# A change to a kernel

A Trainium2 kernel in Tile for eight cores. Each change is traced through the code before it is run; then its result is given, and at the end why.

## The inputs

From the reference program:

~~~python
D_MODEL = 1024
BATCH = 1
SEQ = 256
DEPTH = 2
DEC_BATCH = 1
DEC_SEQ = 1024
PAST_LEN = 256
GRID_W = 64
D_HYENA = 256
D_SCONV = 256
N_HEADS = 8
QK_NOPE = 64
QK_ROPE = 32
QK_DIM = QK_NOPE + QK_ROPE
V_DIM = 64
D_MLA = N_HEADS * V_DIM
D_MIX = D_HYENA + D_SCONV + D_MLA
Q_LORA = 256
KV_LORA = 128
ROPE_THETA = 10000.0
HY_EMB = 33
HY_BANDS = (HY_EMB - 1) // 2
HY_FF = 64
HY_FAST_DECAY = 0.3
HY_SLOW_DECAY = 1.5
HY_TARGET = 1e-2
HY_SHIFT = 0.05
D_FF = ((8 * D_MODEL) // 3 + 255) // 256 * 256
N_IN = 3 * D_HYENA + 3 * D_SCONV + Q_LORA + KV_LORA + QK_ROPE
EPS = 1e-6
Q_BLOCK = 128
kernel_name = 'hybrid_hyena_sconv_mla_diffusion_step'
~~~

The reference program's inputs, by name, type and shape, before any split over the cores:

~~~text
x_prompt: bfloat16 [1, 256, 1024]
x_sample: bfloat16 [1, 1024, 1024]
cache_ckv: bfloat16 [1, 2, 256, 128]
cache_kpe: bfloat16 [1, 2, 256, 32]
c: bfloat16 [1, 1024]
c_ctx: bfloat16 [1024]
w_mod: bfloat16 [2, 1024, 6144]
b_mod: bfloat16 [2, 6144]
g_norm1: bfloat16 [2, 1024]
w_in: bfloat16 [2, 1024, 1952]
hy_conv: bfloat16 [2, 3, 768]
hy_w1: bfloat16 [2, 33, 64]
hy_b1: bfloat16 [2, 64]
hy_freq: bfloat16 [2, 64]
hy_w2: bfloat16 [2, 64, 64]
hy_b2: bfloat16 [2, 64]
hy_w3: bfloat16 [2, 64, 512]
hy_bias: bfloat16 [2, 256]
sc_conv: bfloat16 [2, 3, 256]
g_q: bfloat16 [2, 256]
w_uq: bfloat16 [2, 256, 768]
g_kv: bfloat16 [2, 128]
w_ukv: bfloat16 [2, 128, 1024]
g_qh: bfloat16 [2, 96]
g_kh: bfloat16 [2, 96]
g_grp: bfloat16 [2, 1024]
w_out: bfloat16 [2, 1024, 1024]
g_norm2: bfloat16 [2, 1024]
w_ff_gate: bfloat16 [2, 1024, 2816]
w_ff_up: bfloat16 [2, 1024, 2816]
w_ff_down: bfloat16 [2, 2816, 1024]
~~~

## The kernel

This version passes the check below. Parts that the changes do not touch are left out, as marked.

~~~python
import math
import numpy as np
import ml_dtypes
import concourse.bass as bass
from concourse import mybir
F32 = mybir.dt.float32
BF = mybir.dt.bfloat16
HF = mybir.dt.float16
AF = mybir.ActivationFunctionType
ALU = mybir.AluOpType
AX = mybir.AxisListType
RG = [list(range(8))]
EPS = 1e-6
T = 160
# ... lines 15 to 42 left out
def rot_tabs(L):
    def tab(f):
# ... lines 45 to 47 left out
        st = np.concatenate([np.repeat(s[:, None], 32, 1), np.repeat(-c[:, None], 32, 1)], 1)
# ... lines 49 to 53 left out
def rope_tabs():
    L = 1024
# ... lines 56 to 61 left out
    st = np.stack([-s, s], 2).reshape(L, 32)
    return ct.astype(np.float32), st.astype(np.float32)
def kernel(tc, ins, outs):
    nc = tc.nc
    V, S, G, PE, SY = nc.vector, nc.scalar, nc.gpsimd, nc.tensor, nc.sync
# ... lines 67 to 94 left out
    with ExitStack() as es:
        cp = es.enter_context(tc.sbuf_pool(name="consts", bufs=1))
# ... lines 97 to 99 left out
        fp = fes.enter_context(tc.sbuf_pool(name="filt", bufs=1))
# ... lines 101 to 109 left out
        def bc(ap, shape):
            return ap.broadcast_to(shape)
# ... lines 112 to 115 left out
        def after(ins, other):
            tc.add_manual_dep(ins.ins, other.ins.name, mybir.DependencyInfo(mybir.DependencyClass.Sync, mybir.DependencyReason.DATA), reason="pacing")
# ... lines 118 to 126 left out
        SY.dma_start(out=crow[0:8, :], in_=ins["c"][0, :].rearrange("(a b) -> a b", b=128))
        SY.dma_start(out=crow[8:16, :], in_=ins["c_ctx"][:].rearrange("(a b) -> a b", b=128))
        ident = cp.tile([128, 128], BF, name="ident")
        G.dma_start(out=ident[:], in_=d_id[:, :])
        vrow = cp.tile([50, 128], BF, name="vrow")
        vrow2 = cp.tile([64, 128], BF, name="vrow2")
        def rows(ap):
            return ap.rearrange("l (a b) -> (l a) b", b=128)
        def load_wm(l, mid=None):
            ws = []
            for hh in range(2):
                w = fp.tile([128, 8, 384], BF, tag="wmod", name="wmod", bufs=2)
                bulk(w[:], ins["w_mod"][l][:, hh * 384:(hh + 1) * 384].rearrange("(k p) n -> p k n", p=128))
                ws.append(w)
                if mid is not None and hh == 0:
                    mid()
            return ws
        xin = fp.tile([128, 1024], BF, name="xin")
        xinp = fp.tile([32, 1024], BF, name="xinp")
        FL = {}
        def filter_loads_a():
            pr = FL["pr"] = fp.tile([128, 3], BF, name="prb")
            for i, nme in enumerate(("hy_b1", "hy_b2", "hy_freq")):
                S.dma_start(out=pr[:, i:i + 1], in_=ins[nme][:, :].rearrange("l (k o) -> (l k) o", o=1))
            w2b = FL["w2b"] = fp.tile([128, 64], BF, name="w2b")
            S.dma_start(out=w2b[:], in_=ins["hy_w2"][:, :, :].rearrange("l k c -> (l k) c"))
            zt = FL["zt"] = fp.tile([66, 1280], HF, name="zt")
            S.dma_start(out=zt[:], in_=d_z[:, :])
            w1 = FL["w1"] = fp.tile([66, 128], BF, name="w1b")
            for i in range(2):
                S.dma_start(out=w1[33 * i:33 * i + 33].rearrange("p (l c) -> p l c", l=2), in_=ins["hy_w1"][:, :, :].rearrange("l k c -> k l c"))
        def filter_loads_w():
            w3b = FL["w3b"] = fp.tile([128, 2, 32], BF, name="w3b")
            SY.dma_start(out=w3b[:], in_=ins["hy_w3"][:, :, :].rearrange("l k (h c) -> (l k) h c", h=2)[:, :, bass.ds(pid_sp * 32, 32)])
            win = FL["win"] = fp.tile([128, 10, 2, 32], F32, name="winw")
            SY.dma_start(out=win[:].rearrange("p k i c -> p (k i c)"), in_=d_win[bass.ds(pid_sp, 1)].rearrange("o p c -> (o p) c"))
            bia = FL["bia"] = fp.tile([128, 2, 32], BF, name="hbias")
            for l in range(2):
                SY.dma_start(out=bia[:, l], in_=ins["hy_bias"][l, :].partition_broadcast(128))
        def filter_loads_b():
            for i in range(2):
                SY.dma_start(out=csp[:, i], in_=d_csp[i].rearrange("(k p) f -> p k f", p=128))
                SY.dma_start(out=csrp[:, i, 0], in_=d_csrp[i])
        def later_loads():
            FL["rot"] = fp.tile([128, 5, 2, 128], F32, name="rot")
            for i in range(2):
                for a in range(0, 8, 4):
                    bulk(cs[:, i, a:a + 4], d_cs[i, a * 128:(a + 4) * 128].rearrange("(k p) f -> p k f", p=128), gate=GATE[0])
            bulk(FL["rot"][:], d_rot[:, :, :, :].rearrange("(k p) i b c -> p k i (b c)", p=128))
            for i in range(2):
                bulk(csr[:, i], d_csr[i].rearrange("(k p) f -> p k f", p=128))
        cs = cp.tile([128, 2, 8, 512], HF, name="cs")
        csp = cp.tile([128, 2, 2, 128], HF, name="csp")
        csr = cp.tile([128, 2, 4, 512], HF, name="csr")
        csrp = cp.tile([128, 2, 1, 128], HF, name="csrp")
        sgn = cp.tile([128, 1], F32, name="sgn")
        def load_win(l):
            wl = wi.tile([128, 8, 416], BF, tag="winl", name="winl", bufs=1)
            w = wi.tile([128, 8, 1536], BF, tag="win", name="win", bufs=1)
            src = ins["w_in"][l].rearrange("(k p) n -> p k n", p=128)
            def D(o, i):
                SY.dma_start(out=o, in_=i)
# ... lines 189 to 195 left out
        G.dma_start(out=vrow[32:44, :], in_=rows(ins["b_mod"][:, :]))
        G.dma_start(out=vrow[0:16, :], in_=rows(ins["g_norm1"][:, :]))
        G.dma_start(out=vrow[16:32, :], in_=rows(ins["g_norm2"][:, :]))
        G.dma_start(out=vrow[44:48, :], in_=rows(ins["g_q"][:, :]))
        G.dma_start(out=vrow[48:50, :], in_=ins["g_kv"][:, :])
        def load_x():
            SY.dma_start(out=xin[:], in_=ins["x_sample"][0])
            SY.dma_start(out=xinp[:], in_=ins["x_prompt"][0])
        WM0 = load_wm(0, load_x)
        SY.dma_start(out=sgn[:], in_=d_sgn[:, :])
        wl0 = wi.tile([128, 8, 416], BF, tag="winl", name="winl", bufs=1)
        w0 = wi.tile([128, 8, 1536], BF, tag="win", name="win", bufs=1)
# ... lines 208 to 213 stand in the diff
            SY.dma_start(out=uq[:], in_=ins["w_uq"][l].rearrange("(k p) n -> p k n", p=128))
            uqs.append(uq)
            w = cp.tile([128, 128], BF, name=f"ukv{l}")
            SY.dma_start(out=w[:], in_=ins["w_ukv"][l])
            wukv.append(w)
        gb = fp.tile([128, 2, 2, 96], BF, name="gqb")
        for l in range(2):
            SY.dma_start(out=gb[:, l, 0], in_=ins["g_qh"][l, :].partition_broadcast(128))
            SY.dma_start(out=gb[:, l, 1], in_=ins["g_kh"][l, :].partition_broadcast(128))
        mskt = cp.tile([128, 1], F32, name="mskt")
        SY.dma_start(out=mskt[:], in_=d_msk[bass.ds(pid_sp, 1)].rearrange("o p c -> (o p) c"))
        WIN0 = (wl0, w0)
# ... lines 226 to 229 left out
        csl = cp.tile([16, 128], HF, name="csl")
        S.activation(csl[:], crow[:], AF.Silu)
        ident16 = cp.tile([128, 128], HF, name="ident16")
        V.tensor_copy(ident16[:], ident[:])
        ors = cp.tile([128, 2], F32, name="ors")
        G.memset(ors[:], 1.0)
        orr = cp.tile([128, 2], F32, name="orr")
        ones = {}
        for n in (1024, 512, 256, 128):
            ones[n] = cp.tile([128, 128], BF, name=f"ones{n}")
            G.memset(ones[n][:], 1.0 / n)
        epst = {}
        for n in (1, 96, 128, 512):
            epst[n] = cp.tile([128, 1], F32, name=f"eps{n}")
            G.memset(epst[n][:], EPS * n)
        def table_log_exp():
            tc.keep_in_program_order(S.preload_act_table_set("natural_log_exp_and_others"))
# ... lines 247 to 250 left out
        G.memset(lat[:, 480:640], 0.0)
        gath = pp.tile([128, 10, LAT], HF, name="gath")
        G.memset(gath[:, 0, 672:704], 0.0)
        G.memset(gath[:, 9, 672:704], 0.0)
        zsend = pp.tile([128, 8, 64], HF, name="zsend")
        zrecv = pp.tile([128, 8, 64], HF, name="zrecv")
        ysend = pp.tile([128, 8, 64], HF, name="ysend")
        yrecv = pp.tile([128, 8, 64], HF, name="yrecv")
# ... lines 259 to 263 left out
        cT = cp.tile([128, 8, 2], HF, name="cT")
        vec = cp.tile([128, 114], F32, name="vec")
# ... lines 266 to 276 left out
        gat = cp.tile([128, 16], F32, name="gat")
        modp = cp.tile([128, 2, 12], F32, name="modp")
        modg = cp.tile([128, 2, 8, 12], F32, name="modg")
        mods, Ab = [None, None], [None, None]
        MODP = {}
        def mod_own(l, wm):
# ... lines 283 to 287 left out
            MODP[l] = V.tensor_tensor(out=modp[:, l, :].rearrange("p (m g) -> p m g", g=2), in0=pm[:, 0:12].rearrange("p (m g) -> p m g", g=2),
                            in1=bc(vec[:, 102 + 6 * l:108 + 6 * l].unsqueeze(2), [128, 6, 2]), op=ALU.add)
        def mod_gather(l):
            with tc.collective(replica_groups=RG, shared_outs=[modg[:, l]], sems=1) as cc:
                (rv,) = cc.sems
                inc = cc.remote_dma_broadcast_einops(modg[:, l], modp[:, l], remote_sem=rv, repeat="R p f -> S p R f")
                cc.wait_inc(rv, inc, acquire=[modg[:, l]])
# ... lines 295 to 297 left out
        def mod_put(l):
            md = cp.tile([128, 6, 8, 2], F32, name=f"mod{l}")
            GATE["mod", l] = V.tensor_copy(md[:].rearrange("p a b g -> p (a b g)"), modg[:, l].rearrange("p r f -> p (r f)"))
            ab = cp.tile([128, 2, 8, 2], F32, name=f"ab{l}")
            for i, (si, gi) in enumerate(((1, 0), (4, 16))):
                V.scalar_tensor_tensor(out=ab[:, i], in0=md[:, si], scalar=1.0,
                                       in1=bc(vec[:, gi + 8 * l:gi + 8 * l + 8].unsqueeze(2), [128, 8, 2]), op0=ALU.add, op1=ALU.mult)
            mods[l], Ab[l] = md, ab
        x = pp.tile([128, 8, T], F32, name="x")
        def squares_new():
            return wk.tile([128, 8, T], BF, tag="sq", name="sq", bufs=1)
        sq = squares_new()
        def norm_ms(sq):
# ... lines 311 to 313 left out
            rstd = wk.tile([128, T], F32, tag="rstd", name="rstd", bufs=2)
            rstd_of(rstd[:], ms[:, 0:T])
            return rstd
        def warm(n):
            p = P()
            for _ in range(n):
                PE.matmul(p[:, 0:128], ones[1024][:], ones[1024][:], start=True, stop=True)
        kfs = []
        def filt_mlp():
            w2f = fp.tile([128, 128], BF, name="w2f")
            prf = fp.tile([128, 3], F32, name="prf")
            G.memset(w2f[:], 0.0)
            V.tensor_copy(prf[:], FL["pr"][:])
            V.tensor_scalar(prf[:, 2:3], prf[:, 2:3], 1.0 / (2 * math.pi), None, ALU.mult)
            FL["w2f"], FL["prf"], FL["h"] = w2f, prf, FL["zt"]
            yield
            V.tensor_copy(w2f[0:64, 0:64], FL["w2b"][0:64])
            V.tensor_copy(w2f[64:128, 64:128], FL["w2b"][64:128])
            yield
        def filt_stage(st):
            MAGIC = 12582912.0
            prf, cur = FL["prf"], FL["h"]
            lw = FL["w2f"] if st else FL["w1"]
            u = fp.tile([128, 1280], F32, tag="fu", name="fu")
            n1 = fp.tile([128, 1280], F32, tag="fn", name="fn")
            hn = fp.tile([128, 1280], HF, tag="fh", name="fh", bufs=2)
            FL["h"] = hn
            ch = ((0, 512), (512, 1024), (1024, 1280))
# ... lines 342 to 348 stand in the diff
            for a, b in ch:
                V.tensor_tensor(out=u[:, a:b], in0=u[:, a:b], in1=n1[:, a:b], op=ALU.subtract)
            yield
            for a, b in ch:
                S.activation(hn[:, a:b], u[:, a:b], AF.Sin, scale=2 * math.pi * (1.0 - 1e-6))
        def filt_taps(l):
            hw = fp.tile([128, 10, 2, 32], F32, tag="hw", name="hw")
            q = slice(64 * l, 64 * l + 64)
            for a, n in ((0, 8), (8, 2)):
                p = P()
                for k in range(n):
# ... lines 360 to 368 stand in the diff
            ki = cp.tile([128, 5, 2, 2, 32], HF, name=f"ki{l}")
            for a, nj, f0, nf, mat in ((0, 8, 0, 4, cs), (8, 2, 4, 1, csp)):
                tmps = []
                for i in range(2):
                    p = P()
                    for f in range(nf):
                        for k in range(nj):
                            PE.matmul(p[:, f * 128:(f + 1) * 128], mat[:, i, k, f * 128:(f + 1) * 128], pm2[:, a + k].rearrange("p b c -> p (b c)"), start=(k == 0), stop=(k == nj - 1))
                        yield
                    t_ = fp.tile([128, 512], F32, tag="kt", name="kt", bufs=2)[:].rearrange("p (f c) -> p f c", f=4)
                    V.tensor_tensor(out=t_[:, 0:nf], in0=p[:, 0:nf * 128].rearrange("p (f c) -> p f c", c=128), in1=FL["rot"][:, f0:f0 + nf, i], op=ALU.mult)
                    tmps.append(t_)
                kk = fp.tile([128, 4, 2, 2, 32], F32, tag="kk", name="kk")
                V.tensor_tensor(out=kk[:, 0:nf].rearrange("p f b h c -> p f (b h c)"), in0=tmps[0][:, 0:nf], in1=tmps[1][:, 0:nf], op=ALU.add)
                for b in range(2):
                    V.scalar_tensor_tensor(out=kr[:, f0:f0 + nf, b], in0=bc(FL["bia"][:, l].unsqueeze(1), [128, nf, 32]), scalar=1.0 / (nf * 256), in1=kk[:, 0:nf, b, 0], op0=ALU.mult, op1=ALU.add)
                    for i in range(2):
                        G.tensor_scalar(ki[:, f0:f0 + nf, i, b], kk[:, 0:nf, b, 1], 1.0 if i != b else -1.0, None, ALU.mult)
            kfs.append((kr, ki))
        cr = cond_rows()
        next(cr)
        fm = filt_mlp()
        next(fm)
        st0 = filt_stage(0)
        next(st0)
        next(st0)
        next(cr)
        for _ in st0:
            pass
        warm(16)
        next(fm)
# ... lines 400 to 402 left out
            PE.transpose(pxp[:, k * 32:(k + 1) * 32], xinp[:, k * 128:(k + 1) * 128], ident[0:32, 0:32])
        V.tensor_copy(x[:, :, 0:128], pxs[:].rearrange("p (k t) -> p k t", k=8))
        V.tensor_copy(x[:, :, 128:160], pxp[:, 0:256].rearrange("p (k t) -> p k t", k=8))
        for q in range(2):
            S.activation(sq[:, 4 * q:4 * q + 4], x[:, 4 * q:4 * q + 4], AF.Square)
        for _ in mod_own(0, WM0):
            pass
        mod_put0 = mod_gather(0)
# ... lines 411 to 426 stand in the diff
        sx_ms = norm_ms(sq)
        warm(40)
        def norm_h(rstd, a, b, early=None):
            h = wk.tile([128, 8, T], HF, tag="h", name="h", bufs=1)
            xn = wk.tile([128, 8, T], HF, tag="xn", name="xn", bufs=1)
# ... lines 432 to 452 stand in the diff
            for t_ in range(8):
                g = gath[:, 1 + t_]
                o = (t_ % 4) * 96
                PE.matmul(kb[t_ // 4][:, o:o + 64], g[:, 320:448], wukv[l][:, 0:64], start=True, stop=True)
                PE.matmul(kb[t_ // 4][:, o + 64:o + 96], g[0:32, 480:608], ident[0:32, 0:32], start=True, stop=True)
            for t_ in range(8):
                g = gath[:, 1 + t_]
                for k in range(2):
# ... lines 461 to 465 left out
            AK = wk.tile([128, 768], F32, tag="mix", name="AK")[:].rearrange("p (t c) -> p t c", t=8)
            jk = wk.tile([128, 3, T], BF, tag="sql", name="jk")[:].rearrange("p a b -> p (a b)")[:, 0:384].rearrange("p (t c) -> p t c", t=4)
            rk = wk.tile([128, 8], F32, tag="qr1", name="rk")
            rq = wk.tile([128, 8], F32, tag="qr0", name="rq")
            for b in range(2):
                S.activation(AK[:, 4 * b:4 * b + 4], kv[b], AF.Square)
                V.tensor_reduce(rk[:, 4 * b:4 * b + 4], AK[:, 4 * b:4 * b + 4], AX.X, ALU.add)
            rstd_of(rk[:], rk[:], 96)
            return kv, qv, vb, AK, jk, rk, rq
        def project_in(l, rstd, WIN):
            wl, W = WIN
            if l == 0:
                h = norm_h(rstd, None, None, early=mod_put0)
            else:
                h = norm_h(rstd, Ab[l][:, 0], mods[l][:, 0])
# ... lines 481 to 490 left out
            if l == 0:
                next(st1)
            sql = wk.tile([128, 3, T], BF, tag="sql", name="sql")
            S.activation(sql[:].rearrange("p a b -> p (a b)"), pl[:, 0:480], AF.Square)
            msl = P()
            for i in range(2):
                PE.matmul(msl[:, 0:T], ones[256][:], sql[:, i], start=(i == 0), stop=(i == 1))
            PE.matmul(msl[:, T:2 * T], ones[128][:], sql[:, 2], start=True, stop=True)
            S.copy(lat[0:32, 480:640], pk[0:32, 0:T])
# ... lines 500 to 509 stand in the diff
                                       in1=rl[:, 0 if i < 2 else 1], op0=ALU.mult, op1=ALU.mult)
            with tc.collective(replica_groups=RG, shared_outs=[gath[:]], sems=1) as cc:
                (rv,) = cc.sems
                inc = cc.remote_dma_broadcast_einops(gath[:, 1:9, :], lat[:], remote_sem=rv, repeat="R p f -> S p R f")
# ... lines 514 to 534 stand in the diff
                    V.tensor_copy(bh[:, :, 0:2], gl[:, :, 1:4:2])
                    V.tensor_copy(bh[:, :, 2:4], gr_[:, :, 0:4:2])
                    banks = front_mm(l)
                p = P()
                for i in range(3):
                    t_ = 3 * g3 + i
                    for k in range(8):
                        PE.matmul(p[:, i * T:(i + 1) * T], W[:, k, t_ * 128:(t_ + 1) * 128], h[:, k, :], start=(k == 0), stop=(k == 7))
                pvw = p[:, 0:480].rearrange("p (a t) -> p a t", a=3)
                def evac(g3=g3, pvw=pvw):
                    S.copy(ub[:, 3 * g3:3 * g3 + 3, 1:129], pvw[:, :, 0:128])
                    V.tensor_copy(ub[:, 3 * g3:3 * g3 + 3, 131:163], pvw[:, :, 128:160])
                if g3 < 3:
# ... lines 548 to 559 left out
            return ub, edges, (*banks, evac)
        G.memset(zsend[:], 0.0)
        G.memset(ysend[:], 0.0)
        G.memset(osend[:], 0.0)
        G.memset(KT[96:128, :], 0.0)
        G.memset(KT[96:97, :], 1.0)
        G.memset(QT[96:128, :], 0.0)
        G.memset(VA[:, :, 64:65], 1.0)
        gqk, M1, M2 = [], [], []
        def gains():
            for l in range(2):
                gf = cp.tile([128, 2, 96], F32, name=f"gqk{l}")
# ... lines 572 to 575 left out
                gqk.append(gf)
            V.tensor_scalar(gkv[:], vec[:, 100:102], 128 ** 0.5, None, ALU.mult)
        def rope_tables():
            for l in range(2):
                gf = gqk[l]
                m1 = cp.tile([128, 2, 8, 32], F32, name=f"m1_{l}")
                m2 = cp.tile([128, 2, 8, 32], F32, name=f"m2_{l}")
                for j in (1, 0):
                    G.tensor_tensor(out=m1[:, j], in0=rope[:, :, 0], in1=bc(gf[:, j, 64:96].unsqueeze(1), [128, 8, 32]), op=ALU.mult)
                    for h in range(2):
                        for a in range(2):
                            o = a * 16 + h * 8
                            oo = a * 16 + (1 - h) * 8
                            G.tensor_tensor(out=m2[:, j, :, o:o + 8], in0=rope[:, :, 1, o:o + 8],
                                            in1=bc(gf[:, j, 64 + oo:72 + oo].unsqueeze(1), [128, 8, 8]), op=ALU.mult)
                M1.append(m1)
                M2.append(m2)
        gkv = cp.tile([128, 2], F32, name="gkv")
        cxT = cp.tile([128, 4, 128], HF, name="cxT")
        def context_latents():
            sqc = fp.tile([128, 1280], F32, tag="fu", name="sqc")[:, 0:512].rearrange("p (t c) -> p t c", t=4)
            S.activation(sqc, ck[:], AF.Square)
            rsc = fp.tile([128, 4], F32, name="rsc")
            V.tensor_reduce(rsc[:], sqc, AX.X, ALU.add)
            rstd_of(rsc[:], rsc[:], 128)
            cn = fp.tile([128, 4, 128], HF, name="cn")
            V.tensor_tensor(out=cn[:], in0=ck[:], in1=bc(rsc[:].unsqueeze(2), [128, 4, 128]), op=ALU.mult)
            yield
            ptc = PH()
            for t_ in range(4):
                PE.transpose(ptc[:, t_ * 128:(t_ + 1) * 128], cn[:, t_], ident16[:])
            for l in range(2):
                S.activation(cxT[:, 2 * l:2 * l + 2], ptc[:, l * 256:(l + 1) * 256].rearrange("p (t c) -> p t c", t=2), AF.Copy, scale=gkv[:, l:l + 1])
            yield
        def plain_norm(src, n, l, js, name):
            a = wk.tile([128, 768], F32, tag="mix", name="pna")[:, 0:384].rearrange("p (t c) -> p t c", t=4)
            r = wk.tile([128, 4], F32, tag="pnr", name="pnr")
            o = wk.tile([128, 8, T], HF, tag="ymix", name="pno")[:].rearrange("p a b -> p (a b)")[:, 0:384].rearrange("p (t c) -> p t c", t=4)
            S.activation(a[:, 0:n], src, AF.Square)
            V.tensor_reduce(r[:, 0:n], a[:, 0:n], AX.X, ALU.add)
            rstd_of(r[:, 0:n], r[:, 0:n], 96)
            V.tensor_tensor(out=a[:, 0:n], in0=src, in1=bc(r[:, 0:n].unsqueeze(2), [128, n, 96]), op=ALU.mult)
            for i, j in enumerate(js):
                V.tensor_tensor(out=o[:, 2 * i:2 * i + 2], in0=a[:, 2 * i:2 * i + 2], in1=bc(gqk[l][:, j].unsqueeze(1), [128, 2, 96]), op=ALU.mult)
            return o
        def context_keys(l):
            pm = P()
            for i in range(2):
                PE.matmul(pm[:, i * 96:i * 96 + 64], cxT[:, 2 * l + i], wukv[l][:, 0:64], start=True, stop=True)
                PE.matmul(pm[:, i * 96 + 64:i * 96 + 96], ident[:], ckp[:, 2 * l + i], start=True, stop=True)
# ... lines 626 to 634 left out
        pm2s = []
        UB0, EDGE0, BANK0 = project_in(0, sx_ms, WIN0)
        pm2_0 = pm2s[0]
        rope_tables()
        hand0.__exit__(None, None, None)
        def conv(dst, src, base, tile_i, stride, E=None):
# ... lines 641 to 645 left out
            E.scalar_tensor_tensor(out=dst, in0=src[:, 1:163], scalar=wv(1), in1=dst, op0=ALU.mult, op1=ALU.add)
            E.scalar_tensor_tensor(out=dst, in0=src[:, 2:164], scalar=wv(2), in1=dst, op0=ALU.mult, op1=ALU.add)
        def front(l, open_wa, banks, ub, edges):
            puts = [edges(0)]
            kv, qv, vb, AK, jk, rk, rq, evac = banks
            AQ = wk.tile([128, 2, T], F32, tag="rl", name="AQ")[:].rearrange("p a b -> p (a b)")[:, 0:256].rearrange("p (t c) -> p t c", t=8)
            OK = wk.tile([128, 8, T], HF, tag="ymix", name="OK")[:].rearrange("p a b -> p (a b)")[:, 0:768].rearrange("p (t c) -> p t c", t=8)
            OQ = wk.tile([128, 8, T], HF, tag="xn", name="OQ", bufs=1)[:].rearrange("p a b -> p (a b)")[:, 0:768].rearrange("p (t c) -> p t c", t=8)
# ... lines 654 to 658 left out
            for b in range(2):
                V.tensor_tensor(out=AK[:, 4 * b:4 * b + 4], in0=kv[b], in1=bc(rk[:, 4 * b:4 * b + 4].unsqueeze(2), [128, 4, 96]), op=ALU.mult)
# ... lines 661 to 663 left out
            def rope(j, a, o):
# ... lines 665 to 669 left out
                G.tensor_tensor(out=t1, in0=a, in1=M1[l][:, j], op=ALU.mult)
# ... lines 671 to 675 left out
                if j:
                    V.tensor_tensor(out=o[:, :, 0:64], in0=AK[:, :, 0:64], in1=bc(gqk[l][:, 1, 0:64].unsqueeze(1), [128, 8, 64]), op=ALU.mult)
                V.tensor_tensor(out=o[:, :, 64:96], in0=t1, in1=t2, op=ALU.add)
# ... lines 679 to 708 left out
            wa = open_wa()
            zp4 = wa.tile([128, 2, 128], HF, tag="zp4", name="zp4")
            glp = wa.tile([128, 5, 256], HF, tag="glp", name="glp")
# ... lines 712 to 714 left out
            def hyena_in():
# ... lines 716 to 725 left out
                with tc.collective(replica_groups=RG, shared_outs=[zrecv[:]], sems=1) as cc:
                    (rv,) = cc.sems
                    inc = cc.remote_dma_broadcast_einops(zrecv[:], zsend[:], remote_sem=rv, rearrange="R p S f -> S p R f")
                    cc.wait_inc(rv, inc, acquire=[zrecv[:]])
                yield
            return wa, cv, hyena_in, glp
        def prompt_qkv(l, wa, glp):
            pm = P()
            for i in range(2):
                c = slice(i * 128, (i + 1) * 128)
                PE.matmul(pm[:, i * 96:i * 96 + 64], glp[:, 2, c], wukv[l][:, 0:64], start=True, stop=True)
                PE.matmul(pm[:, i * 96 + 64:i * 96 + 96], glp[0:32, 3, c], ident[0:32, 0:32], start=True, stop=True)
                for k in range(2):
                    PE.matmul(pm[:, 192 + i * 96:288 + i * 96], glp[:, k, c], uqs[l][:, k, :], start=(k == 0), stop=(k == 1))
                PE.matmul(pm[:, 384 + i * 64:448 + i * 64], glp[:, 2, c], wukv[l][:, 64:128], start=True, stop=True)
            o = wk.tile([128, 8, T], HF, tag="ymix", name="pno")[:].rearrange("p a b -> p (a b)")[:, 0:384].rearrange("p (t c) -> p t c", t=4)
            a = wk.tile([128, 768], F32, tag="mix", name="pna")[:, 0:384].rearrange("p (t c) -> p t c", t=4)
            r = wk.tile([128, 4], F32, tag="pnr", name="pnr")
            src = pm[:, 0:384].rearrange("p (t c) -> p t c", t=4)
            for i in range(4):
                S.activation(a[:, i], src[:, i], AF.Square, accum_out=r[:, i:i + 1])
            S.copy(VA[:, 8:10, 0:64], pm[:, 384:512].rearrange("p (t c) -> p t c", t=2))
            rstd_of(r[:], r[:], 96)
            for i in range(4):
                S.activation(a[:, i], src[:, i], AF.Copy, scale=r[:, i:i + 1])
            for i, j in enumerate((1, 0)):
                G.tensor_tensor(out=o[:, 2 * i:2 * i + 2], in0=a[:, 2 * i:2 * i + 2], in1=bc(gqk[l][:, j].unsqueeze(1), [128, 2, 96]), op=ALU.mult)
            yield
            pt = PH()
            for i in range(4):
                PE.transpose(pt[0:96, i * 128:(i + 1) * 128], o[:, i, :], ident16[:])
            S.copy(KT[0:96, 1024:1280], pt[0:96, 0:256])
            S.copy(QT[0:96, 1024:1280], pt[0:96, 256:512])
# ... lines 759 to 782 left out
        def attend(half, wa):
            q0 = 512 * half
            if half < 2:
                ks = list(range(8)) + [10, 11]
                o = ACC()
                pend = []
                def pv():
                    ki, t_, pt_ = pend.pop(0)
                    for i in range(4):
                        PE.matmul(o[:, i * 65:(i + 1) * 65], pt_[:, i * 128:(i + 1) * 128], VA[:, t_, :], start=(ki == 0 and i == 0), stop=(ki == len(ks) - 1 and i == 3), skip_group_check=True)
                for ki, t_ in enumerate(ks):
                    p = P()
                    PE.matmul(p[:, 0:512], KT[:, t_ * 128:(t_ + 1) * 128], QT[:, q0:q0 + 512], start=True, stop=True)
                    pt_ = wa.tile([128, 512], HF, tag="pt", name="pt", bufs=4)
                    S.activation(pt_[:], p[:, 0:512], AF.Exp)
                    pend.append((ki, t_, pt_))
                    if len(pend) > 3:
                        pv()
                    yield
                while pend:
                    pv()
                yield
                ov = o[:, 0:260].rearrange("p (s c) -> p s c", s=4)
                rec = wa.tile([128, 4, 1], F32, tag="rec", name="rec", bufs=2)
                V.reciprocal(rec[:], ov[:, :, 64:65])
                V.tensor_tensor(out=osend[:, 4 * half:4 * half + 4, 0:64], in0=ov[:, :, 0:64], in1=bc(rec[:], [128, 4, 64]), op=ALU.mult)
                return
            pts = []
            for t_ in (8, 9):
                p = P()
                PE.matmul(p[:, 0:256], KT[:, t_ * 128:(t_ + 1) * 128], QT[:, q0:q0 + 256], start=True, stop=True)
                pt_ = wa.tile([128, 256], HF, tag="pt2", name="pt2", bufs=2)
                S.activation(pt_[:, 0:256], p[:, 0:256], AF.Exp)
                pts.append((pt_, t_))
                yield
            for hh in range(2):
                o = ACC()
                for i in range(4):
                    s_ = 4 * hh + i
                    for ki, (pt_, t_) in enumerate(pts):
                        PE.matmul(o[0:32, i * 65:(i + 1) * 65], pt_[:, s_ * 32:(s_ + 1) * 32], VA[:, t_, :], start=(ki == 0), stop=(ki == 1))
                ov = o[0:32, 0:260].rearrange("p (s c) -> p s c", s=4)
                rec = wa.tile([128, 4, 1], F32, tag="rec", name="rec", bufs=2)
                V.reciprocal(rec[0:32], ov[:, :, 64:65])
                V.tensor_tensor(out=osend[0:32, 4 * hh:4 * hh + 4, 64:128], in0=ov[:, :, 0:64], in1=bc(rec[0:32], [32, 4, 64]), op=ALU.mult)
        def long_conv_in(l, wa, banks):
            zx = wa.tile([128, 1024], HF, tag="zx", name="zx")[:].rearrange("p (r a c) -> p r a c", r=8, a=2)
            S.copy(zx[:, :, :, 0:32], zrecv[:].rearrange("p r (a c) -> p r a c", a=2))
            S.activation(zx[:, :, :, 32:64], zrecv[:].rearrange("p r (a c) -> p r a c", a=2), AF.Copy, scale=sgn[:])
            yield
            for pr_i, (n, mat) in enumerate(((4, cs), (1, csp))):
                p = banks[pr_i] = (ACC if pr_i == 0 else P)()
                for f in range(n):
                    for i in range(2):
                        for k in range(8):
                            lt = mat[:, i, k if n == 4 else k // 4, f * 128:(f + 1) * 128]
                            PE.matmul(p[:, (2 * f + i) * 64:(2 * f + i + 1) * 64], lt, zx[:, k, pr_i], start=(k == 0), stop=(k == 7))
                    yield
# ... lines 841 to 854 left out
        def long_conv_out(l, wa, Ys):
            for pr_i, (n, mat) in enumerate(((4, cs), (1, csp))):
# ... lines 857 to 873 left out
                yb = wa.tile([128, 8, 32], F32, tag="yb", name="yb")
                S.activation(yb[0:m], pvw[:, :, 1], AF.Copy, scale=sgn[0:m, :])
                V.tensor_tensor(out=ysend[0:m, :, oc:oc + 32], in0=pvw[:, :, 0], in1=yb[0:m], op=ALU.add)
                yield
        def pool_conv(dst, src, base, stride, tmp):
            for tap in range(3):
                c = base + tap * stride
                w = bc(vec[:, c:c + 2].unsqueeze(2), [128, 2, 162])
                G.tensor_tensor(out=tmp if tap else dst, in0=src[:, :, tap:tap + 162], in1=w, op=ALU.mult)
                if tap:
                    G.tensor_tensor(out=dst, in0=dst, in1=tmp, op=ALU.add)
        def short_conv(l, ub, cv, res):
# ... lines 886 to 888 left out
            G.tensor_tensor(out=pc_[:], in0=ub[:, 8:10], in1=ub[:, 10:12], op=ALU.mult)
# ... lines 890 to 892 left out
            mix = wk.tile([128, 768], F32, tag="mix", name="mix")[:, 0:4 * T].rearrange("p (a t) -> p a t", a=4)
            for c0, c1, uo in ((0, 128, 0), (128, 160, 130)):
                G.tensor_tensor(out=mix[:, 2:4, c0:c1], in0=sc[:, :, uo:uo + c1 - c0], in1=ub[:, 6:8, uo + 1:uo + 1 + c1 - c0], op=ALU.mult)
            ymix = wk.tile([128, 8, T], HF, tag="ymix", name="ymix")
            sqm = wk.tile([128, 4, T], BF, tag="sqm", name="sqm")
            rgs = {}
            def grp_norm_a(j):
                V.tensor_tensor(out=sqm[:, 2 * j:2 * j + 2], in0=mix[:, 2 * j:2 * j + 2], in1=mix[:, 2 * j:2 * j + 2], op=ALU.mult)
# ... lines 901 to 903 left out
                rg = rgs[j] = wk.tile([128, T], F32, tag="rstd", name="rg", bufs=2)
                rstd_of(rg[:], msg[:, 0:T])
            def grp_norm_b(j):
                rg = rgs[j]
                for i in range(2):
                    c = 32 + 8 * l + 2 * j + i
                    V.scalar_tensor_tensor(out=ymix[:, 2 * j + i], in0=mix[:, 2 * j + i], scalar=vec[:, c:c + 1], in1=rg[:], op0=ALU.mult, op1=ALU.mult)
            res.extend([ymix, mix, grp_norm_a, grp_norm_b])
# ... lines 912 to 922 left out
        for l in range(2):
            md, ab = mods[l], Ab[l]
            if l == 0:
                ub, edges, banks = UB0, EDGE0, BANK0
            else:
                wi_es = ExitStack()
                wi = wi_es.enter_context(tc.sbuf_pool(name="winp1", bufs=1, side="right", reuse_waits="tile"))
                WIN = load_win(1)
                with tc.manual_schedule(engines={ET.PE, ET.DVE, ET.Activation}):
                    ub, edges, banks = project_in(1, norm_ms(sq), WIN)
# ... lines 933 to 941 left out
            wa, cv, hyena_in, glp = front(l, open_wa, banks, ub, edges)
            hand.__exit__(None, None, None)
            hand = tc.manual_schedule(engines={ET.PE, ET.DVE, ET.Activation, ET.Pool})
            hand.__enter__()
            hy = hyena_in()
            if l == 0:
                d0, mo = filt_dft(0, pm2_0), mod_own(1, WM1)
                fa = {n: [d0] for n in range(12)}
                for n in range(6, 12):
                    fa[n].append(mo)
            else:
# ... lines 953 to 968 stand in the diff
                fb[1].extend([d0, d0])
            if l == 0:
                for _ in mo:
                    pass
            put1 = scores_max(1, wa, fb)
# ... lines 974 to 1002 stand in the diff
            next(at2)
            next(at2)
            py = PH()
            yc = wa.tile([128, 2, 256], HF, tag="yc", name="yc")
            V.tensor_copy(yc[:, 0].rearrange("p (r c) -> p r c", r=8), yrecv[:, :, 0:32])
            V.tensor_copy(yc[0:32, 1].rearrange("p (r c) -> p r c", r=8), yrecv[0:32, :, 32:64])
            for j in range(2):
                PE.transpose(py[:, j * T:j * T + 128], yc[:, 0, j * 128:(j + 1) * 128], ident16[:])
                PE.transpose(py[:, j * T + 128:(j + 1) * T], yc[0:32, 1, j * 128:(j + 1) * 128], ident16[0:32, 0:32])
            pyv = py[:, 0:2 * T].rearrange("p (j t) -> p j t", j=2)
            V.tensor_tensor(out=mix[:, 0:2, 0:128], in0=pyv[:, :, 0:128], in1=cv[:, 0:2, 0:128], op=ALU.mult)
            V.tensor_tensor(out=mix[:, 0:2, 128:160], in0=pyv[:, :, 128:160], in1=cv[:, 0:2, 130:162], op=ALU.mult)
            for _ in at1:
                pass
            for _ in at2:
                pass
            with tc.collective(replica_groups=RG, shared_outs=[orecv[:]], sems=1) as cc:
                (rv,) = cc.sems
                inc = cc.remote_dma_broadcast_einops(orecv[:], osend[:], remote_sem=rv, rearrange="R p S f -> S p R f")
                cc.wait_inc(rv, inc, acquire=[orecv[:]])
            on = wa.tile([128, 1024], HF, tag="zx", name="on")[:].rearrange("p (i c) -> p i c", i=2)
            def own_attn_norm():
                osq = wa.tile([128, 512], F32, tag="hyA", name="osq", bufs=1)[:, 0:512].rearrange("p (r c) -> p r c", r=8)
                osp = wa.tile([128, 512], F32, tag="hyB", name="osp", bufs=1)[0:32, 0:512].rearrange("p (r c) -> p r c", r=8)
# ... lines 1027 to 1031 left out
            grp_norm_a(0)
            grp_norm_b(0)
            if l == 0:
                for _ in range(5):
                    next(d1)
            own_attn_norm()
            if l == 0:
                for _ in d1:
                    pass
                fes.close()
                wf = es.enter_context(tc.sbuf_pool(name="ffw", bufs=1, reuse_waits="tile"))
            wo = wf.tile([128, 8, 1024], BF, tag="wo", name="wo", bufs=1)
            for i in range(2):
                bulk(wo[:, 4 * i:4 * i + 4], ins["w_out"][l][512 * i:512 * i + 512].rearrange("(k p) n -> p k n", p=128), gate=GATE[l])
            GU, WD = [], []
            for g in range(11):
                c = slice(g * 256, (g + 1) * 256)
                w = wf.tile([128, 8, 2, 256], BF, tag="gu", name="gu", bufs=4)
                D = bulk if g < 4 else (lambda o, i: SY.dma_start(out=o, in_=i))
                D(w[:, :, 0], ins["w_ff_gate"][l][:, c].rearrange("(k p) n -> p k n", p=128))
                D(w[:, :, 1], ins["w_ff_up"][l][:, c].rearrange("(k p) n -> p k n", p=128))
                GU.append(w)
                w = wf.tile([128, 2, 1024], BF, tag="wd", name="wd", bufs=4)
                D(w[:], ins["w_ff_down"][l][c, :].rearrange("(k p) n -> p k n", p=128))
                WD.append(w)
# ... lines 1057 to 1059 left out
            for k in (2, 3, 0, 1):
                for m in range(8):
                    PE.matmul(acc_of(m), wo[:, k, m * 128:(m + 1) * 128], ymix[:, k], start=(k == 2 and m < 3), stop=False, skip_group_check=True)
# ... lines 1063 to 1066 left out
            for j in range(4):
                c = 8 * l + 4 + j
                if j % 2:
                    V.tensor_scalar(ymix[:, 4 + j], po[:, j * T:(j + 1) * T], gat[:, c:c + 1], None, ALU.mult)
                else:
                    S.activation(ymix[:, 4 + j], po[:, j * T:(j + 1) * T], AF.Copy, scale=gat[:, c:c + 1])
            hand.__exit__(None, None, None)
            sq = squares_new()
            for m in range(8):
                for k in (4, 5, 6, 7):
                    PE.matmul(acc_of(m), wo[:, k, m * 128:(m + 1) * 128], ymix[:, k], start=False, stop=(k == 7), skip_group_check=True)
                for c0, c1, g in GR:
                    V.scalar_tensor_tensor(out=x[:, m, c0:c1], in0=acc_of(m)[:, c0:c1], scalar=md[:, 2, m, g:g + 1], in1=x[:, m, c0:c1], op0=ALU.mult, op1=ALU.add)
# ... lines 1080 to 1122 left out
                fin = wk.tile([128, 8, T], BF, tag="xn", name="fin", bufs=1)
# ... lines 1124 to 1139 left out
        with tc.collective(replica_groups=RG, shared_outs=[f[:] for f in fg] + fgp, sems=6) as cc:
            ops = [(fg[0][:], fs[:, 0]), (fg[1][:], fs[:, 1]), (fgp[0], fsp[:, 0]), (fg[2][:], fs[:, 2]), (fg[3][:], fs[:, 3]), (fgp[1], fsp[:, 1])]
            incs = [cc.remote_dma_broadcast_einops(d, s_, remote_sem=cc.sems[i], repeat="R p f -> S p R f") for i, (d, s_) in enumerate(ops)]
            for i, (d, s_) in enumerate(ops):
                cc.wait_inc(cc.sems[i], incs[i], acquire=[d])
# ... lines 1145 to 1150 left out
~~~

## The check

Each version is built for the chip and then run in the instruction-level simulator with its race detector on. The run must end, and the outputs must be finite and agree with the reference within bounds. A version can fail by a data race, a semaphore race, a deadlock, NaN or inf, wrong values, a read of memory that it has not written, or a refusal by the build. The simulator fills memory that was never written with NaN and refuses most reads of bytes that still belong to an earlier tile. Tile gives a tile its slot at its first write; tiles of one tag take their slots in the order in which the code first writes them, while other ready work may be reordered; a deadlock over slots is found when the kernel is built. The race detector takes semaphore waits and drains, with what follows from them, as order. Queue order serves between TensorE's matmuls and transposes, except in the row-tile case below; on another engine it does not order a compute instruction's write after an earlier compute instruction's read, whatever the distance. It also counts as data races, when nothing orders them, two engines on one PSUM bank and 32-partition quadrant, reads included; two matmuls from different row tiles of one tiling mode into one bank and quadrant; and two Pool instructions in which different Q7 cores both read or both write the same 16 partitions, the cores being counted from each operand's start partition. A wait on an engine's compute instruction covers its earlier compute instructions. Most reads of SBUF or PSUM bytes last written under another tensor's name are refused, padding included.

## Change 1, to the kernel above

~~~diff
--- before.py
+++ after.py
@@ -208,6 +208,13 @@
         win_src0 = ins["w_in"][0].rearrange("(k p) n -> p k n", p=128)
         filter_loads_w()
         SY.dma_start(out=wl0[:], in_=win_src0[:, :, 1536:1952])
+        ckp = cp.tile([128, 4, 32], BF, name="ckp")
+        SY.dma_start(out=ckp[:], in_=ins["cache_kpe"][0].rearrange("l (t p) c -> p (l t) c", p=128))
+        ck = fp.tile([128, 4, 128], BF, name="ck")
+        SY.dma_start(out=ck[:], in_=ins["cache_ckv"][0].rearrange("l (t p) c -> p (l t) c", p=128))
+        SY.dma_start(out=vrow2[0:16, :], in_=rows(ins["g_grp"][:, :]))
+        SY.dma_start(out=vrow2[16:52, :], in_=ins["hy_conv"][:, :, :].rearrange("l t (a b) -> (l t a) b", b=128))
+        SY.dma_start(out=vrow2[52:64, :], in_=ins["sc_conv"][:, :, :].rearrange("l t (a b) -> (l t a) b", b=128))
         uqs, wukv = [], []
         for l in range(2):
             uq = cp.tile([128, 2, 96], BF, name=f"uq{l}")
@@ -342,7 +349,8 @@
             for a, b in ch:
                 p = P()
                 PE.matmul(p[:, 0:b - a], lw[:], cur[:, a:b], start=True, stop=True)
-                V.tensor_scalar(u[:, a:b], p[:, 0:b - a], prf[:, st:st + 1], prf[:, 2:3], ALU.add, ALU.mult)
+                g_ = V.tensor_scalar(u[:, a:b], p[:, 0:b - a], prf[:, st:st + 1], prf[:, 2:3], ALU.add, ALU.mult)
+                FL.setdefault(("gate", st), g_)
             yield
             for a, b in ch:
                 V.tensor_scalar(n1[:, a:b], u[:, a:b], MAGIC, -MAGIC, ALU.add, ALU.add)
@@ -360,9 +368,9 @@
                     PE.matmul(p[:, k * 64:(k + 1) * 64], FL["h"][q, (a + k) * 128:(a + k + 1) * 128], FL["w3b"][q].rearrange("k h c -> k (h c)"), start=True, stop=True)
                 V.tensor_tensor(out=hw[:, a:a + n], in0=p[:, 0:n * 64].rearrange("p (k h c) -> p k h c", k=n, h=2), in1=FL["win"][:, a:a + n], op=ALU.mult)
             pm2 = fp.tile([128, 10, 2, 64], HF, tag="pm2", name="pm2", bufs=2)
-            V.tensor_tensor(out=pm2[:, :, 0, 0:32], in0=hw[:, :, 0], in1=hw[:, :, 1], op=ALU.add)
-            V.tensor_tensor(out=pm2[:, :, 0, 32:64], in0=hw[:, :, 0], in1=hw[:, :, 1], op=ALU.subtract)
-            V.tensor_scalar(pm2[:, :, 1], pm2[:, :, 0], sgn[:], None, ALU.mult)
+            G.tensor_tensor(out=pm2[:, :, 0, 0:32], in0=hw[:, :, 0], in1=hw[:, :, 1], op=ALU.add)
+            G.tensor_tensor(out=pm2[:, :, 0, 32:64], in0=hw[:, :, 0], in1=hw[:, :, 1], op=ALU.subtract)
+            G.tensor_scalar(pm2[:, :, 1], pm2[:, :, 0], sgn[:], None, ALU.mult)
             return pm2
         def filt_dft(l, pm2):
             kr = cp.tile([128, 5, 2, 32], HF, name=f"kr{l}")
@@ -411,16 +419,8 @@
         st1 = filt_stage(1)
         next(st1)
         table_log_exp()
-        tiny = SY.dma_start(out=vrow2[0:16, :], in_=rows(ins["g_grp"][:, :]))
-        after(tiny, MODP[0])
-        SY.dma_start(out=vrow2[16:52, :], in_=ins["hy_conv"][:, :, :].rearrange("l t (a b) -> (l t a) b", b=128))
-        SY.dma_start(out=vrow2[52:64, :], in_=ins["sc_conv"][:, :, :].rearrange("l t (a b) -> (l t a) b", b=128))
         for a in range(0, 1536, 384):
-            after(SY.dma_start(out=w0[:, :, a:a + 384], in_=win_src0[:, :, a:a + 384]), tiny)
-        ckp = cp.tile([128, 4, 32], BF, name="ckp")
-        SY.dma_start(out=ckp[:], in_=ins["cache_kpe"][0].rearrange("l (t p) c -> p (l t) c", p=128))
-        ck = fp.tile([128, 4, 128], BF, name="ck")
-        SY.dma_start(out=ck[:], in_=ins["cache_ckv"][0].rearrange("l (t p) c -> p (l t) c", p=128))
+            after(SY.dma_start(out=w0[:, :, a:a + 384], in_=win_src0[:, :, a:a + 384]), FL["gate", 1])
         rope = fp.tile([128, 8, 2, 32], F32, name="rope")
         SY.dma_start(out=rope[:], in_=d_rope[:, :, :].rearrange("(k p) i c -> p k i c", p=128))
         filter_loads_b()
@@ -432,21 +432,23 @@
             def xmul(q):
                 k2 = slice(2 * q, 2 * q + 2)
                 V.tensor_tensor(out=xn[:, k2, 0:128], in0=x[:, k2, 0:128], in1=bc(rstd[:, 0:128].unsqueeze(1), [128, 2, 128]), op=ALU.mult)
-            V.tensor_tensor(out=xn[:, :, 128:160], in0=x[:, :, 128:160], in1=bc(rstd[:, 128:160].unsqueeze(1), [128, 8, 32]), op=ALU.mult)
+            G.tensor_tensor(out=xn[:, :, 128:160], in0=x[:, :, 128:160], in1=bc(rstd[:, 128:160].unsqueeze(1), [128, 8, 32]), op=ALU.mult)
+            xmul(0)
+            xmul(1)
             if early is not None:
-                for q in range(4):
-                    xmul(q)
+                xmul(2)
+                xmul(3)
                 early()
                 a, b = Ab[0][:, 0], mods[0][:, 0]
-            V.tensor_tensor(out=xn[:, :, 128:160], in0=xn[:, :, 128:160], in1=bc(a[:, :, 1:2], [128, 8, 32]), op=ALU.mult)
-            V.tensor_tensor(out=h[:, :, 128:160], in0=xn[:, :, 128:160], in1=bc(b[:, :, 1:2], [128, 8, 32]), op=ALU.add)
+            G.tensor_tensor(out=xn[:, :, 128:160], in0=xn[:, :, 128:160], in1=bc(a[:, :, 1:2], [128, 8, 32]), op=ALU.mult)
+            G.tensor_tensor(out=h[:, :, 128:160], in0=xn[:, :, 128:160], in1=bc(b[:, :, 1:2], [128, 8, 32]), op=ALU.add)
             for q in range(4):
-                if early is None:
-                    xmul(q)
                 k = 2 * q
                 V.tensor_scalar(h[:, k, 0:128], xn[:, k, 0:128], a[:, k, 0:1], b[:, k, 0:1], ALU.mult, ALU.add)
                 k = 2 * q + 1
                 S.activation(h[:, k, 0:128], xn[:, k, 0:128], AF.Identity, scale=a[:, k, 0:1], bias=b[:, k, 0:1])
+                if early is None and q < 2:
+                    xmul(q + 2)
             return h
         def front_mm(l):
             kb, qb, vb = [P(), P()], [ACC(), ACC()], ACC()
@@ -500,10 +502,6 @@
             S.copy(lat[:, 640:672], pl[:, 448:480])
             rl = wk.tile([128, 2, T], F32, tag="rl", name="rl")
             rstd_of(rl[:].rearrange("p a b -> p (a b)"), msl[:, 0:2 * T])
-            if l == 0:
-                for _ in st1:
-                    pass
-                table_log_exp()
             for i in range(3):
                 gcol = 96 + 2 * l + i if i < 2 else 100 + l
                 GATE[l] = V.scalar_tensor_tensor(out=lat[:, i * T:(i + 1) * T], in0=pl[:, i * T:(i + 1) * T], scalar=vec[:, gcol:gcol + 1],
@@ -514,21 +512,25 @@
                 cc.wait_inc(rv, inc, acquire=[gath[:]])
             ub = wk.tile([128, 12, 164], HF, tag="ub", name="ub")
             for g3 in range(4):
-                if l == 0 and g3 == 1:
+                if l == 0 and g3 == 0:
                     gains()
                     cl = context_latents()
                     next(cl)
-                    pm2s.append(filt_taps(0))
-                if l == 0 and g3 == 2:
-                    next(cl)
+                if l == 0 and g3 == 1:
                     pvb = PB()
                     PE.transpose(pvb[:, 0:64], vrow2[:, :], ident[0:64, 0:64])
                     V.tensor_copy(vec[:, 32:96], pvb[:, 0:64])
                     V.tensor_scalar(gat[:], vec[:, 32:48], 512 ** 0.5, None, ALU.mult)
+                    next(cl)
                     ckeys_put = context_keys(0)
+                if l == 0 and g3 == 2:
+                    ckeys_put()
+                    for _ in st1:
+                        pass
+                    table_log_exp()
                 if g3 == 3:
                     if l == 0:
-                        ckeys_put()
+                        pm2s.append(filt_taps(0))
                     bh = wk.tile([128, 8, 4], HF, tag="bh", name="bh")
                     gl = gath[:, bass.ds(pid_v, 1), 672:704].rearrange("p o (k c) -> p (o k) c", c=4)
                     gr_ = gath[:, bass.ds(pid_v + 2, 1), 672:704].rearrange("p o (k c) -> p (o k) c", c=4)
@@ -953,16 +955,18 @@
                 fa = {n: [] for n in range(12)}
             fa[5] = [hy]
             fa[7].append(hy)
+            pq, at0 = prompt_qkv(l, wa, glp), attend(0, wa)
+            fa[9].append(pq)
             put0 = scores_max(0, wa, fa)
             res = []
             scg = short_conv(l, ub, cv, res)
             banks, Ys = {}, []
-            lci, pq, at0 = long_conv_in(l, wa, banks), prompt_qkv(l, wa, glp), attend(0, wa)
+            lci = long_conv_in(l, wa, banks)
             mul = long_conv_mul(l, wa, banks, Ys)
             lco = long_conv_out(l, wa, Ys)
             fb = {n: [] for n in range(12)}
-            for n, gs in {0: [put0, scg], 1: [lci], 2: [at0], 3: [lci, at0], 4: [lci, at0], 5: [lci, at0], 6: [lci, at0], 7: [lci, at0],
-                          8: [mul, pq, at0], 9: [mul, at0], 10: [at0], 11: [pq, at0]}.items():
+            for n, gs in {0: [scg], 1: [lci], 2: [put0, pq], 3: [lci, at0], 4: [lci, at0], 5: [lci, at0], 6: [lci, at0], 7: [lci, at0],
+                          8: [mul, at0], 9: [mul, at0], 10: [at0], 11: [at0]}.items():
                 fb[n].extend(gs)
             if l == 0:
                 fb[0].append(d0)
@@ -974,29 +978,30 @@
             if l == 0:
                 for _ in d0:
                     pass
-            next(lco)
             for _ in pq:
                 pass
+            next(scg)
+            ymix, mix, grp_norm_a, grp_norm_b = res
             put2 = scores_max(2, wa, {})
+            next(lco)
             next(put1)
-            next(lco)
             for _ in at0:
                 pass
-            next(scg)
-            for _ in lco:
-                pass
-            with tc.collective(replica_groups=RG, shared_outs=[yrecv[:]], sems=1) as cc:
-                (rv,) = cc.sems
-                inc = cc.remote_dma_broadcast_einops(yrecv[:], ysend[:], remote_sem=rv, rearrange="R p S f -> S p R f")
-                cc.wait_inc(rv, inc, acquire=[yrecv[:]])
-            next(put2)
-            ymix, mix, grp_norm_a, grp_norm_b = res
             at1, at2 = attend(1, wa), attend(2, wa)
             for n in range(10):
                 next(at1)
+                if n in (1, 2, 3):
+                    next(lco)
                 if n == 3:
+                    with tc.collective(replica_groups=RG, shared_outs=[yrecv[:]], sems=1) as cc:
+                        (rv,) = cc.sems
+                        inc = cc.remote_dma_broadcast_einops(yrecv[:], ysend[:], remote_sem=rv, rearrange="R p S f -> S p R f")
+                        cc.wait_inc(rv, inc, acquire=[yrecv[:]])
+                if n == 4:
+                    next(put2)
+                if n == 5:
                     grp_norm_a(1)
-                if n == 6:
+                if n == 8:
                     grp_norm_b(1)
             if l == 0:
                 d1 = filt_dft(1, filt_taps(1))
~~~

### Trace

1. Hunks in order.
- Hunk 1: the DMAs of `ckp`, `ck` and `vrow2` (rows 0:16, 16:52, 52:64) move up on SY, ahead of `uqs`.
- Hunk 2: the `tensor_scalar` on `u` is kept as `FL["gate", st]`.
- Hunk 3: three operations on `pm2` move from VectorE to Pool.
- Hunk 4: the old loads go; the `w0` loads are paced by `FL["gate", 1]` instead of `tiny`.
- Hunk 5: `norm_h` puts the prompt columns of `xn` and `h` on Pool and reorders `xmul`.
- Hunk 6: the drain of `st1` and `table_log_exp()` leave their place before the latent evacuation.
- Hunk 7: the `g3` schedule changes: `gains` and the first `next(cl)` go to 0; `vrow2`, the second `next(cl)` and `context_keys` to 1; `ckeys_put` and the drain of `st1` to 2; `filt_taps(0)` to 3.
- Hunk 8: `pq` and `at0` are made earlier, and `fa[9]` and `fb` change.
- Hunk 9: `scg`, `lco`, the `yrecv` collective, `put2` and `grp_norm_*(1)` move.

2. Hunk 1. Are the tiles and sources there at the new place? `vrow2 = cp.tile([64, 128], ...)` stands well above. `ckp` and `ck` are still made once, and rows 16+36+12 cover 16:64. The later `PE.transpose(pvb[:, 0:64], vrow2[:, :], ...)` therefore reads 64 written rows. This closes.

3. Hunks 2 and 4. Is the key set before use? `FL.setdefault(("gate", st), g_)` runs in the first part of `filt_stage(1)`, at `next(st1)`, and `FL["gate", 1]` is the same tuple key. `setdefault` keeps the first chunk's instruction. That instruction depends on `cur` from stage 0, `w2f` and `prf`, none of which waits on `w0`. No cycle arises from the pacing edge.

4. Hunk 3. Is Pool legal here? `hw`, `pm2` and `sgn` are SBUF tiles, so the Trainium skill's ban on Pool operands in PSUM is not met. All operands start at partition 0 and span 128, so each Q7 core reads back only the 16 partitions it wrote. The read of `pm2[:, :, 0]` after its writes stays within a core, and it and the reads from PE are tracked by Tile. This closes.

5. Hunk 5, with `early is None`: `xmul(0)`, `xmul(1)`; at q=0, k=0 and 1 are consumed and `xmul(2)` follows; at q=1, `xmul(3)` follows; q=2 reads k=4 and 5, from `xmul(2)`; q=3 reads k=6 and 7, from `xmul(3)`. At q=2 and 3 nothing is added. With `early` set, all four precede `early()`. The Pool operations use `x`, `rstd`, `a`, `b`, `xn` and `h`, all SBUF on 128 partitions from 0. The VectorE part covers columns 0:128 and the Pool part 128:160. All elements of `h` are still written before the matmuls.

6. Hunk 6: where does `st1` stand when its drain is removed? The generator has two yields. The first follows the writes of `u`. Between it and the second are the writes of `n1` and `V.tensor_tensor(out=u[:, a:b], in0=u[:, a:b], in1=n1[:, a:b], op=ALU.subtract)`. After the second come only the three `S.activation(hn[:, a:b], u[:, a:b], AF.Sin, ...)`. The `next(st1)` just before `table_log_exp()` takes it to the first yield, and the `next(st1)` in `project_in` to the second. From there to `for _ in st1: pass`, the three Sin reads of `u` are still to be issued. The old code issued them before the latent evacuation, so before any `g3` step.

7. Hunk 7, slots. Which tags are touched between those points? At `g3 == 0` the first `next(cl)` runs `context_latents`, whose first line is `sqc = fp.tile([128, 1280], F32, tag="fu", name="sqc")`. In `filt_stage`, `u = fp.tile([128, 1280], F32, tag="fu", name="fu")` has the same pool and tag. The pool is `tc.sbuf_pool(name="filt", bufs=1)`, and neither tile passes `bufs`, unlike `fh`, `kt` and `pm2`. Tag `fu` therefore has one slot.

8. Trips by hand over that slot. Stage 0's `u`: written, subtracted, read by Sin, all before stage 1. Stage 1's `u` takes the slot at the first `next(st1)`, and it is released only after its last accessor, the third Sin. `sqc` needs the slot at its first write, `S.activation(sqc, ck[:], AF.Square)`, at `g3 == 0`. The Sin reads are issued at `g3 == 2`. Both the Square and the Sin are ScalarE instructions.

9. Can ScalarE run the Sin first? `project_in(0, ...)` is called before `hand0.__exit__(None, None, None)`, so it lies in a hand-written schedule. The line that enters `hand0` is left out, so its engine list is not seen; the printed hand schedules both list `ET.Activation`. If ScalarE is kept in program order there, the Square waits for the release of stage 1's `u`, that release waits for the Sin, and the Sin stands behind the Square on the same queue. The Trainium skill's PSUM page gives ScalarE's queue as strict FIFO, so the chip would not undo it either. That is a cycle, met on the first pass of layer 0. If ScalarE were free in `hand0`, the Sin could be pulled forward and the cycle would vanish.

10. Could an old arrangement show the contrast? Before, the drain of `st1` preceded the collective on `gath`, so the third Sin came before the Square at `g3 == 1`, and the single slot was free. The move of the drain past `next(cl)` is what reverses the two.

11. Rest of hunk 7. `gains` precedes `context_latents`, and `gkv` is read only in its second part. `vec[:, 32:96]` is written at `g3 == 1`, before `gat`. `filt_taps(0)` at `g3 == 3` follows the Sin that fills `FL["h"]`. The `fh` tag has two slots for two stages. These close.

12. Hunk 8. `pq`'s first part takes tags `ymix`, `mix` and `pnr` at `fa[9]`, and its transposes of `o` run at `fb[2]`. `scg` runs once at `fb[0]`, between them. Whether it takes `mix` before its first yield depends on lines 886 to 888 and 890 to 892, which are left out. The second `next(scg)` comes after `for _ in pq`. Nothing printed closes or opens a fault here.

13. Hunk 9. `lco` is advanced once, then at n=1, 2 and 3: four times. Two yields of `long_conv_out` are certain, one per `pr_i`; lines 857 to 873 are left out, so a total of four is not visible. The collective follows the last advance, and `yrecv` is read by `yc` after ten steps of `at1`. `res` is unpacked after the second `next(scg)`.

14. Weighing. The strongest finding is steps 6 to 9: one slot of tag `fu`, whose third holder is to be written on ScalarE ahead of the second holder's last reads on ScalarE. With the order held by hand, the build finds a deadlock over the slot, before any simulated value matters. The remaining doubts are the unseen engine list of `hand0` and the unseen yields of `scg` and `lco`. The forecast is a deadlock.

Verdict before the run: it deadlocks (chance of passing: 6 in 100).

### Result

The version deadlocked.

~~~text
concourse.bass_interp.DeadlockException: Deadlock detected!
Tile sqc_541 (needed by I-542, InstActivation from kernel.py::599) is waiting for a slot of tag 'fu' of pool 'filt' (bufs=1); all of that tag's slots are held by fu_362.
If the tiles on a line above must be live at the same time, raise bufs= for their tag or give some of them another tag.
Core 0, ins I-544, InstTensorReduce from kernel.py::601 deadlocked waiting for instruction I-542, InstActivation from kernel.py::599 to complete in instruction I-544
Core 0, ins I-545, InstActivation from kernel.py::255 deadlocked waiting for instruction I-544, InstTensorReduce from kernel.py::601 to complete in instruction I-545
Core 0, ins I-545, InstActivation from kernel.py::255 deadlocked waiting for instruction I-542, InstActivation from kernel.py::599 to start in instruction I-545
Core 0, ins I-546, InstActivation from kernel.py::256 deadlocked waiting for instruction I-545, InstActivation from kernel.py::255 to complete in instruction I-546
Core 0, ins I-548, InstTensorTensor from kernel.py::604 deadlocked waiting for instruction I-546, InstActivation from kernel.py::256 to complete in instruction I-548
Core 0, ins I-548, InstTensorTensor from kernel.py::604 deadlocked waiting for instruction I-544, InstTensorReduce from kernel.py::601 to start in instruction I-548
Core 0, ins I-574, InstTensorCopy from kernel.py::547 deadlocked waiting for instruction I-546, InstActivation from kernel.py::256 to start in instruction I-574
Core 0, ins I-575, InstTensorCopy from kernel.py::548 deadlocked waiting for instruction I-574, InstTensorCopy from kernel.py::547 to complete in instruction I-575
Core 0, ins I-575, InstTensorCopy from kernel.py::548 deadlocked waiting for instruction I-548, InstTensorTensor from kernel.py::604 to start in instruction I-575
Core 0, ins I-578, InstTensorCopy from kernel.py::522 deadlocked waiting f
~~~

## Trying a fix

Steps 6 to 9 found it: fu_362 is stage 1's `u`, unreleased until the Sin reads drained at `g3 == 2`, while sqc_541 asks for the one slot of `fu` in I-542 (599, the Square) at `g3 == 0`. I-544, at 601, waits behind it. The message is cut after I-575. `fn` is already free.

~~~diff
--- before.py
+++ after.py
@@ -596,5 +596,5 @@
         cxT = cp.tile([128, 4, 128], HF, name="cxT")
         def context_latents():
-            sqc = fp.tile([128, 1280], F32, tag="fu", name="sqc")[:, 0:512].rearrange("p (t c) -> p t c", t=4)
+            sqc = fp.tile([128, 1280], F32, tag="fn", name="sqc")[:, 0:512].rearrange("p (t c) -> p t c", t=4)
             S.activation(sqc, ck[:], AF.Square)
             rsc = fp.tile([128, 4], F32, name="rsc")
~~~

Stage 1's `n1` is last read by the VectorE subtract, issued at `next(st1)` in `project_in` before `g3 == 0`, so `fn` frees without the Sin. The shape equals `n1`'s, so the pool does not grow. The Square writes all 512 columns that the reduce reads. Left are later faults the deadlock may have hidden: the earlier `pq`, the unseen yields of `lco`, and PSUM slots around `g3` 1 to 3. Passing is more likely than not. Chance of passing: 76 in 100.

The patched version passed the check.

The run confirms that freeing `sqc` from tag `fu` clears the deadlock, and that none of the later faults the forecast feared trips the check; the patched version was not run on a chip. The patch cures the fault and keeps the late Sin. The Square now follows the VectorE subtract on `n1`, which the code already issues before it, so nothing of the change is given up. The single run proves no hunk alone.

## Why change 1 failed

With one slot per tag, the next tile is first written only after the holder's last access, so where an engine kept in program order makes both, it must be given that access before the new tile's write. The code's `bufs=1` and the message give the slot count. In the passing kernel `for _ in st1: pass` stood before the collective on `gath`, ahead of the first `next(cl)`, and that placement kept the shared tag harmless.

On a chip. The build stops while the instructions are being ordered, so no program exists and nothing reaches a chip.

The trace in hindsight. The forecast was right, and steps 7 to 9 decided it. Step 2 has one false figure: the 16, 36 and 12 rows cover 0:64, not 16:64; its conclusion that all 64 rows are written holds. Step 9 left open whether ScalarE is kept in program order under `hand0`, whose opening line is left out; the deadlock, and its end when only the tag of `sqc` is changed, show that the Sin reads were held behind the Square. The doubts of steps 12 and 13, over the unseen yields of `scg` and `lco`, are settled for the check by the patched version, which keeps that schedule and passes.

To carry over. When the draining of a generator is moved later in a hand-ordered schedule, list the tiles its remaining instructions still access, and check that no tile which needs one of their slots is first written before the new drain, either on the engine of those instructions or on one whose work that engine awaits before them.
